# A change to a kernel

A Trainium2 kernel in Tile for eight cores. Each change is traced through the code before it is run; then its result is given, and at the end why.

## The inputs

From the reference program:

~~~python
D_MODEL = 4096
BATCH = 1
SEQ = 256
DEPTH = 1
POOL_WINDOWS = (2, 4, 8, 16)
POOL_GROUPS = 4
POOL_WIDTH = D_MODEL // 2
POOL_GROUP_DIM = POOL_WIDTH // POOL_GROUPS
HEAD_DIM = 128
N_Q_HEADS = D_MODEL // 256
N_KV_HEADS = N_Q_HEADS // 4
GQA_GROUP = N_Q_HEADS // N_KV_HEADS
NSA_WIDTH = N_Q_HEADS * HEAD_DIM
KV_WIDTH = N_KV_HEADS * HEAD_DIM
N_NSA_BRANCHES = 3
CMP_BLOCK = 32
CMP_STRIDE = 16
SLC_BLOCK = 64
SLC_TOPK = 16
WINDOW = 512
Q_BLOCK = 128
N_MERGE = 2
IN_WIDTHS = (POOL_WIDTH, POOL_WIDTH, NSA_WIDTH, NSA_WIDTH, KV_WIDTH, KV_WIDTH, KV_WIDTH, KV_WIDTH, KV_WIDTH, KV_WIDTH, N_NSA_BRANCHES * N_Q_HEADS, N_MERGE * D_MODEL)
IN_WIDTH = 2 * POOL_WIDTH + 2 * NSA_WIDTH + 6 * KV_WIDTH + N_NSA_BRANCHES * N_Q_HEADS + N_MERGE * D_MODEL
EPS = 1e-6
NEG_INF = -1e30
FORCED_SCORE = 1e6
kernel_name = 'hybrid_pool_nsa_gated_trunk'
_drawn_inputs = setup_float32
def setup_float32(seed: int = 0) -> dict:
    key = jax.random.key(0)
    ks = jax.random.split(key, 16)
    def nrm(k, shape, s):
        return jax.random.normal(k, shape, jnp.float32) * s
    return {
        'x': nrm(ks[0], (BATCH, SEQ, D_MODEL), 1.0),
        'norm_g': 1.0 + nrm(ks[1], (DEPTH, D_MODEL), 0.02),
        'w_in': nrm(ks[2], (DEPTH, D_MODEL, IN_WIDTH), D_MODEL ** -0.5),
        'merge_bias': nrm(ks[3], (DEPTH, N_MERGE, D_MODEL), 0.01),
        'pool_w': nrm(ks[4], (DEPTH, POOL_GROUPS, POOL_GROUP_DIM, POOL_GROUP_DIM), POOL_GROUP_DIM ** -0.5),
        'pool_scale': 1.0 + nrm(ks[5], (DEPTH, POOL_WIDTH), 0.1),
        'q_norm_g': 1.0 + nrm(ks[6], (DEPTH, HEAD_DIM), 0.02),
        'k_norm_g': 1.0 + nrm(ks[7], (DEPTH, N_NSA_BRANCHES, HEAD_DIM), 0.02),
        'cmp_pe': nrm(ks[8], (DEPTH, 2, CMP_BLOCK, HEAD_DIM), 0.1),
        'cmp_w1': nrm(ks[9], (DEPTH, 2, CMP_BLOCK * HEAD_DIM, HEAD_DIM), (CMP_BLOCK * HEAD_DIM) ** -0.5),
        'cmp_b1': nrm(ks[10], (DEPTH, 2, HEAD_DIM), 0.01),
        'cmp_w2': nrm(ks[11], (DEPTH, 2, HEAD_DIM, HEAD_DIM), HEAD_DIM ** -0.5),
        'w_pool_up': nrm(ks[12], (DEPTH, POOL_WIDTH, D_MODEL), POOL_WIDTH ** -0.5),
        'w_nsa_up': nrm(ks[13], (DEPTH, NSA_WIDTH, D_MODEL), NSA_WIDTH ** -0.5),
        'w_out': nrm(ks[14], (DEPTH, D_MODEL, D_MODEL), D_MODEL ** -0.5),
    }
def setup_float32(seed=0):
    import zlib
    import numpy as np
    out = dict(_drawn_inputs(seed))
    spreads = {}
    factors = {'norm_g': 6.14,
     'merge_bias': 36.201,
     'q_norm_g': 8.0,
     'k_norm_g': 8.0,
     'cmp_pe': 6.917,
     'cmp_b1': 27.772}
    for name, (base, spread) in spreads.items():
        noise = np.random.default_rng([zlib.crc32(name.encode()), seed]).standard_normal(out[name].shape)
        drawn = base * np.exp(spread * noise) if base else spread * noise
        out[name] = jnp.asarray(drawn.astype(out[name].dtype))
    for name, factor in factors.items():
        out[name] = (out[name] * factor).astype(out[name].dtype)
    return out
def setup_inputs():
    return {k: jnp.asarray(v).astype(jnp.bfloat16) for k, v in setup_float32(0).items()}
~~~

## The kernel

This version passes the check below. Parts that the changes do not touch are left out, as marked.

~~~python
from contextlib import ExitStack
import ml_dtypes
import numpy as np
from concourse import bass, mybir
F32 = mybir.dt.float32
F16 = mybir.dt.float16
ENG = mybir.EngineType
BF = mybir.dt.bfloat16
ALU = mybir.AluOpType
ACTF = mybir.ActivationFunctionType
AX = mybir.AxisListType
EPS = 1e-6
NEG = -1e30
T = 256
KT = 32
C_PU, C_PZ, C_Q, C_NZ, C_KV, C_G, C_M = 0, 2048, 4096, 6144, 8192, 11264, 11312
FA, FP = 3, 5
POOLF0 = 4 * FA * 128
def input_shard_spec():
# ... lines 20 to 26 stand in the diff
    f[:, :, 4] = (np.arange(128) >= 31)[None]
    f[:, :, 5] = 1.0
    for t in range(2):
        tok = t * 128 + p
        key = np.arange(256)[None]
        f[:, :, 6 + t * 256:6 + (t + 1) * 256] = np.where(key <= tok, key - tok, NEG)
# ... lines 33 to 38 stand in the diff
        for t in range(256):
            lo = max(t + 1 - w, 0)
            for s in range(lo, t + 1):
                a[g, s % 128, s // 128, t] += 1.0 / (t + 1 - lo)
            a[g, t % 128, t // 128, t] -= 1.0
    return f, ident, a.reshape(4, 128, 512).astype(ml_dtypes.bfloat16)
def kernel(tc, ins, outs):
    nc = tc.nc
    x = ins["x"][0]
    w_in = ins["w_in"][0]
    w_pu = ins["w_pool_up"][0]
    w_nu = ins["w_nsa_up"][0]
    w_o = ins["w_out"][0]
    out = outs[0][0]
    cf, cid, ca = const_tables()
# ... lines 54 to 70 stand in the diff
        xres = P.tile([128, 2, 512], BF, name="xres")
        gvec = P.tile([32, 128], BF, name="gvec")
        gT = P.tile([128, 32], F32, name="gT")
        vecs = P.tile([128, 128], BF, name="vecs")
        vT = P.tile([128, 128], F32, name="vT")
        ident = P.tile([128, 128], BF, name="ident")
        identf = P.tile([128, 128], F32, name="identf")
        ss = P.tile([128, 2, 8], F32, name="ss")
        rstd = P.tile([128, 2], F32, name="rstd")
        rstd_bc = P.tile([128, T], F32, name="rstd_bc")
        mh = P.tile([128, 2, FP], F32, name="mh")
        th = P.tile([128, 2, FP, T], BF, name="th")
        pg = P.tile([128, FP, 128], F32, name="pg")
# ... lines 84 to 94 stand in the diff
                with ExitStack() as st:
                    S = st.enter_context(tc.sbuf_pool(name="arm", bufs=1))
                    W = st.enter_context(tc.sbuf_pool(name="w", bufs=8))
                    TMP = st.enter_context(tc.sbuf_pool(name="tmp", bufs=2))
                    nmm = 4 if attn else 6
                    MM = st.enter_context(tc.psum_pool(name="mm", bufs=nmm))
                    MS = st.enter_context(tc.psum_pool(name="ms", bufs=8 - nmm))
                    st.enter_context(tc.manual_schedule(engines={ENG.PE, ENG.Activation, ENG.DVE, ENG.SP}))
                    def bank():
                        return MM.tile([128, 512], F32, name="mm", tag="mm")
                    def misc(dt=F32):
                        return MS.tile([128, 512 if dt == F32 else 1024], dt, name="ms", tag="ms")
                    def wtile():
                        return W.tile([128, 4096], BF, name="wt", tag="wt")
                    def chunks(n, ncol):
                        m = 4096 // ncol
                        return [(k, min(m, n - k)) for k in range(0, n, m)]
                    def rows(src, r0, nk, c0, ncol):
                        return src[r0:r0 + nk * 128, bass.ds(c0, ncol)].rearrange("(k p) c -> p k c", p=128)
                    def wload(src, r0, c0, ncol, nk):
                        v = wtile()[:, :nk * ncol].rearrange("p (k c) -> p k c", k=nk)
                        nc.sync.dma_start(out=v, in_=rows(src, r0, nk, c0, ncol))
                        return v
                    def fill(gen, n):
                        for _ in range(n):
                            if next(gen, None) is None:
                                return
# ... lines 122 to 129 stand in the diff
                    ci = 1 if attn else 0
                    loads += [(32, ins["cmp_pe"][0, ci])]
                    loads += [(4, ins["pool_scale"][0, bass.ds(h * 512, 512)].rearrange("(k p) -> k p", p=128))]
                    for m in range(2):
                        loads += [(nf, mb[m, bass.ds(f0, nf * 128)].rearrange("(k p) -> k p", p=128))]
                    r = 0
                    for n, src in loads:
                        nc.gpsimd.dma_start(out=vecs[r:r + n, :], in_=src)
                        r += n
# ... lines 139 to 156 stand in the diff
                    psv = misc(BF)
                    nc.tensor.transpose(psv[:, 0:32], gvec[:], ident[0:32, 0:32])
                    nc.vector.tensor_copy(gT[:], psv[:, 0:32])
                    def xtrans(c):
                        ps = misc(BF)
# ... lines 162 to 164 left out
                        for k in range(4):
                            kt = c * 4 + k
# ... lines 167 to 170 left out
                    def xsq(c):
                        junk = TMP.tile([128, 512], BF, name="junk", tag="junk")
                        nc.scalar.activation(junk[:], xc[c][:, 0, :], ACTF.Square, accum_out=ss[:, 0, c:c + 1])
                        junk2 = TMP.tile([128, 512], BF, name="junk2", tag="junk2")
                        nc.vector.tensor_tensor_reduce(out=junk2[:], in0=xc[c][:, 1, :], in1=xc[c][:, 1, :], scale=1.0, scalar=0.0, op0=ALU.mult, op1=ALU.add, accum_out=ss[:, 1, c:c + 1])
                    def mm_t(acc, wk, kt, nb):
                        for i in range(nb):
                            nc.tensor.matmul(acc[i // 2][:, (i % 2) * 256:(i % 2) * 256 + 256], lhsT=wk[:, i * 128:(i + 1) * 128], rhs=xgT[:, kt, :],
                                             start=(kt == 0 and i % 2 == 0), stop=(kt == 31), skip_group_check=True)
                    def mm_tok(acc, wk, kt, ncol):
                        for t in range(2):
# ... lines 182 to 188 stand in the diff
                        if c < 7:
                            xtrans(c + 1)
                            xsq(c + 1)
                        if c == 2:
                            psv = misc(BF)
                            nc.tensor.transpose(psv[:, :nv], vecs[:nv, :], ident[:nv, :nv])
                            nc.vector.tensor_copy(vT[:, :nv], psv[:, :nv])
                            nc.vector.tensor_scalar(out=mh[:, :, :nf], in0=vT[:, V_MB:V_MB + 2 * nf].rearrange("p (m f) -> p m f", m=2), scalar1=0.5, scalar2=None, op0=ALU.mult)
                        for k in range(4):
                            kt = c * 4 + k
                            (mm_t if attn else mm_tok)(acc, wc[c // 2][:, kt % 8, :], kt, 4 if attn else 512)
                    def group_t(src, src_c, ncol, post, parts=None):
                        nb = ncol // 128
                        acc = [bank() for _ in range((nb + 1) // 2)]
                        for k0, nk in chunks(32, ncol):
                            if parts is None:
                                wv = wload(src, k0 * 128, src_c, ncol, nk)
                            else:
                                wv = wtile()[:, :nk * ncol].rearrange("p (k c) -> p k c", k=nk)
# ... lines 208 to 215 left out
                    def post_z(i, ps):
                        zs = TMP.tile([128, T], F32, name="zs", tag="zs")
# ... lines 218 to 234 left out
                    def mgroups():
                        for m in range(2):
                            def post_m(i, ps, m=m):
                                ms = TMP.tile([128, T], F32, name="ms_", tag="zs")
                                nc.vector.tensor_tensor(ms[:], ps, rstd_bc[:], op=ALU.mult)
                                nc.scalar.activation(th[:, m, i, :], ms[:], ACTF.Tanh, scale=0.5, bias=mh[:, m, i:i + 1])
                            yield from group_t(w_in, C_M + m * 4096 + f0, nf * 128, post_m)
                    def hidden(ckv):
                        Mt = S.tile([128, 32, 16], BF, name="Mt")
                        cv = ckv[:].rearrange("p (n l) -> p l n", l=16)
                        for hf in range(2):
                            nc.vector.tensor_tensor(Mt[:, hf * 16:(hf + 1) * 16, 0:15], cv[:, :, hf:hf + 15],
                                                    vT[:, V_PE + hf * 16:V_PE + hf * 16 + 16].rearrange("p (l o) -> p l o", o=1).broadcast_to([128, 16, 15]), op=ALU.add)
                        return Mt
                    def hidden_mm(Mt, w1):
                        psh = misc()
                        for l in range(32):
                            nc.tensor.matmul(psh[:, 0:15], lhsT=w1[:, l, :], rhs=Mt[:, l, 0:15], start=(l == 0), stop=(l == 31))
                        hs = S.tile([128, 16], F32, name="hs")
                        nc.vector.tensor_scalar(out=hs[:, 0:15], in0=psh[:, 0:15], scalar1=vT[:, V_B1 + ci:V_B1 + ci + 1], scalar2=None, op0=ALU.add)
                        ht = S.tile([128, 16], F32, name="ht")
                        nc.scalar.activation(ht[:, 0:15], hs[:, 0:15], ACTF.Tanh, scale=0.5)
                        nc.vector.tensor_scalar(out=ht[:, 0:15], in0=ht[:, 0:15], scalar1=0.5, scalar2=0.5, op0=ALU.mult, op1=ALU.add)
                        hid = S.tile([128, 16], BF, name="hid")
                        nc.vector.tensor_tensor(hid[:, 0:15], ht[:, 0:15], hs[:, 0:15], op=ALU.mult)
                        return hid
                    def w12():
                        w1 = wtile()[:].rearrange("p (l c) -> p l c", l=32)
                        nc.sync.dma_start(out=w1, in_=ins["cmp_w1"][0, ci].rearrange("(l p) c -> p l c", p=128))
                        w2 = S.tile([128, 128], BF, name="w2")
                        nc.sync.dma_start(out=w2[:], in_=ins["cmp_w2"][0, ci])
                        return w1, w2
                    kg = S.tile([128, 3], F32, name="kg")
# ... lines 268 to 347 stand in the diff
                                K = 128 * (t + 1)
                                ps = misc()
                                v = ps[:, 0:2 * K].rearrange("p (b k) -> p b k", b=2)
                                for b in range(2):
                                    qk(v[:, b, :], j, t, kT[:, b, 0:K])
                                sbs[j, t] = v
                        def stB1(j):
# ... lines 355 to 365 left out
                        def stB2(j):
                            for t in range(2):
                                K = 128 * (t + 1)
                                sb, sums = sbs[j, t]
                                nc.vector.reciprocal(sums[:], sums[:])
                                nc.vector.tensor_tensor(sums[:], sums[:], gt[:, t, j, 1:3], op=ALU.mult)
                                pb = TMP.tile([128, 2, K], BF, name="pb", tag=f"pb{t}")
                                for b in range(2):
                                    nc.vector.tensor_scalar(out=pb[:, b, :], in0=sb[:, b, :], scalar1=sums[:, b:b + 1], scalar2=None, op0=ALU.mult)
                                sbs[j, t] = pb
                        def stC(j):
# ... lines 377 to 384 left out
                            ptb = TMP.tile([128, 1024], BF, name="ptb", tag="ptb")
                            nc.scalar.copy(ptb[:, 0:768], pt[:, 0:768])
                            nc.scalar.copy(ptb[0:15, 768:1024], pt[0:15, 768:1024])
                            sbs[j] = ptb
                        def stD(j):
                            ptb = sbs[j]
# ... lines 391 to 433 stand in the diff
                        smv = sm[:].rearrange("p (j t) -> p j t", t=2)
                        for t in range(2):
# ... lines 436 to 442 stand in the diff
                                stB2(j + 1)
# ... lines 444 to 452 stand in the diff
                        zg = group_t(w_in, h * 512 + C_PZ, 512, post_z)
                        rstd_calc(zg)
                        nc.vector.tensor_scalar(out=kg[:], in0=vT[:, V_KG:V_KG + 3], scalar1=vT[:, V_QG:V_QG + 1], scalar2=None, op0=ALU.mult)
                        sch = S.tile([128, 4], F32, name="sch")
                        nc.vector.tensor_scalar(out=sch[:], in0=vT[:, V_SC:V_SC + 4], scalar1=0.5, scalar2=None, op0=ALU.mult)
                        for t in range(2):
                            nc.scalar.activation(u[:, t, :], acc[t][:], ACTF.Copy, scale=rstd[:, t:t + 1])
                        drain(zg)
# ... lines 461 to 464 left out
                        w1, w2 = w12()
# ... lines 466 to 468 left out
                        for fb in range(4):
                            ps = misc()
# ... lines 471 to 473 left out
                            fill(kgp, 8)
                        drain(kgp)
                        Mt = hidden(ckk)
                        for ob in range(4):
                            ps = misc()
                            for k in range(4):
                                nc.tensor.matmul(ps[:, 0:256], lhsT=pw[:, k, ob * 128:(ob + 1) * 128], rhs=mT[:, k, :], start=(k == 0), stop=(k == 3))
                            nc.vector.scalar_tensor_tensor(out=mine[:, ob, :], in0=ps[:, 0:256], scalar=sch[:, ob:ob + 1], in1=sz[:, ob, :], op0=ALU.mult, op1=ALU.mult)
                        cc.remote_dma_broadcast_einops(every[:], mine[:], remote_sem=s_gp, repeat="R p a f -> S p R a f")
                        hid = hidden_mm(Mt, w1)
                        mg = mgroups()
                        fill(mg, 4)
                        psc = misc()
                        nc.tensor.matmul(psc[0:15, 0:128], lhsT=hid[:, 0:15], rhs=w2[:], start=True, stop=True)
                        kcf = S.tile([16, 128], F32, name="kcf")
# ... lines 489 to 493 left out
                        nc.vector.tensor_scalar(out=kcb[0:15, :], in0=psc[0:15, 0:128], scalar1=ks2[0:15, 1:2], scalar2=None, op0=ALU.mult)
                        fill(mg, 4)
                        pst = misc()
                        nc.tensor.transpose(pst[:, 0:15], kcb[0:15, :], identf[0:15, 0:15])
# ... lines 498 to 503 stand in the diff
                        for k0, nk in chunks(16, nf * 128):
                            v = wload(src, k0 * 128, f0, nf * 128, nk)
                            upw += [v[:, k, :] for k in range(nk)]
# ... lines 507 to 513 stand in the diff
                        for b in range(nf):
                            for kt in range(16):
                                nc.tensor.matmul(bk[b][:, 0:128], lhsT=upw[kt][:, b * 128:(b + 1) * 128], rhs=every[:, 2 * (kt // 4) + 1, kt % 4, hs_], start=(kt == 0), stop=(kt == 15))
                            nc.vector.scalar_tensor_tensor(out=pg[:, b, :], in0=th[:, 0, b, hs_], scalar=1.0, in1=bk[b][:, 0:128], op0=ALU.add, op1=ALU.mult)
                        for b in range(nf):
                            for kt in range(16):
                                nc.tensor.matmul(bk[b][:, 128:256], lhsT=upw[16 + kt][:, b * 128:(b + 1) * 128], rhs=every[:, 2 * (kt // 4), kt % 4, hs_], start=(kt == 0), stop=(kt == 15))
                            yt = TMP.tile([128, 128], F32, name="yt", tag="yt")
# ... lines 522 to 528 stand in the diff
                            if kt < 4 * FA:
                                slot, b = 2 * (kt // FA), kt % FA
                            else:
# ... lines 532 to 542 stand in the diff
~~~

## The check

Each version is built for the chip and then run in the instruction-level simulator with its race detector on. The run must end, and the outputs must be finite and agree with the reference within bounds. A version can fail by a data race, a semaphore race, a deadlock, NaN or inf, wrong values, a read of memory that it has not written, or a refusal by the build. The simulator fills memory that was never written with NaN and refuses most reads of bytes that still belong to an earlier tile. Tile gives a tile its slot at its first write; tiles of one tag take their slots in the order in which the code first writes them, while other ready work may be reordered; a deadlock over slots is found when the kernel is built.

## Change 1, to the kernel above

~~~diff
--- before.py
+++ after.py
@@ -20,7 +20,7 @@
     return {}
 def const_tables():
     p = np.arange(128)[:, None]
-    f = np.zeros((4, 128, 4 + 2 + 512 + 32 + 128), np.float32)
+    f = np.zeros((4, 128, 4 + 2 + 512 + 32 + 128 + 5), np.float32)
     for h in range(4):
         for j in range(4):
             f[h, :, j] = 2.0 ** (-8.0 * (4 * h + j + 1) / 16)
@@ -33,6 +33,9 @@
         end = np.arange(15)[None] * 16 + 31
         f[:, :, 518 + t * 16:518 + t * 16 + 15] = np.where(end <= tok, end - tok, NEG)
     f[:, :, 550:678] = np.eye(128)
+    for h in range(4):
+        for i in range(5):
+            f[h, :, 678 + i] = 1.0 if (h * 5 + i) // 4 in (1, 3) else 0.0
     ident = np.eye(128).astype(ml_dtypes.bfloat16)
     a = np.zeros((4, 128, 2, 256), np.float64)
     for g, w in enumerate((2, 4, 8, 16)):
@@ -54,17 +57,20 @@
     cf_d = nc.inline_tensor(cf, name="cf")
     cid_d = nc.inline_tensor(cid, name="cid")
     ca_d = nc.inline_tensor(ca, name="ca")
-    pid = nc.partition_id()
-    h = pid // 2
     with ExitStack() as es:
         P = es.enter_context(tc.sbuf_pool(name="main", bufs=1))
         xgT = P.tile([128, KT, T], BF, name="xgT")
         every = P.tile([128, 8, 4, T], BF, name="every")
         mine = P.tile([128, 4, T], BF, name="mine")
-        yall = [P.tile([128, 8, FP, 128], BF, name=f"yall{i}") for i in range(2)]
+        yk = P.tile([128, 2 * 8 * FP * 128], BF, name="yk")
+        yall = [yk[:, i * 5120:(i + 1) * 5120].rearrange("p (s a f) -> p s a f", s=8, a=FP) for i in range(2)]
+        kvall = yk[:].bitcast(F16).rearrange("p (s u f) -> p s u f", s=8, u=5)
+        kvunit = yk[:].bitcast(F16).rearrange("p (u f) -> p u f", u=40)
         ymine = [P.tile([128, FP, 128], BF, name=f"ymine{i}") for i in range(2)]
         osz = [(0, 0, 512), (1, 0, 256), (1, 256, 256)]
-        oall = [P.tile([128, 8, n], BF, name=f"oall{i}") for i, (_, _, n) in enumerate(osz)]
+        xo = P.tile([128, 8192], BF, name="xo")
+        xall = xo[:].rearrange("p (c t f) -> p c t f", c=8, t=2)
+        oall = [xo[:, o * 8:(o + n) * 8].rearrange("p (r f) -> p r f", r=8) for o, n in ((0, 512), (512, 256), (768, 256))]
         omine = [P.tile([128, n], BF, name=f"omine{i}") for i, (_, _, n) in enumerate(osz)]
         kcall = P.tile([128, 8, 16], F16, name="kcall")
         kcmine = P.tile([128, 16], F16, name="kcmine")
@@ -84,11 +90,27 @@
         mhalf = P.tile([128, 16], F32, name="mhalf")
         nc.vector.memset(mhalf[:], -0.5)
         nc.vector.memset(kcmine[:], 0.0)
-        with tc.collective(replica_groups=[list(range(8))], sems=8,
-                           shared_outs=[every[:], kcall[:]] + [t[:] for t in yall + oall]) as cc:
-            s_kc, s_gp, s_gn = cc.sems[0:3]
+        warm = P.tile([128, 512], BF, name="warm")
+        nc.vector.memset(warm[:], 0.0)
+        xc = [xall[:, c] for c in range(8)]
+        def xload(c):
+            nc.sync.dma_start(out=xc[c], in_=x[:, c * 512:(c + 1) * 512].rearrange("(t p) c -> p t c", p=128))
+        nc.scalar.dma_start(out=gvec[:], in_=ins["norm_g"][0, :].rearrange("(k p) -> k p", p=128))
+        nc.scalar.dma_start(out=ident[:], in_=cid_d[:, :])
+        xload(0)
+        xload(1)
+        with tc.psum_pool(name="warmp", bufs=1) as WP:
+            wps = WP.tile([128, 512], F32, name="wps")
+            for i in range(9):
+                nc.tensor.matmul(wps[:], lhsT=warm[:, 0:128], rhs=warm[:], start=True, stop=True)
+        pid = nc.partition_id()
+        h = pid // 2
+        with tc.collective(replica_groups=[list(range(8))], sems=10,
+                           shared_outs=[every[:], kcall[:], yk[:], xo[:]]) as cc:
+            s_kc, s_gp, s_kv = cc.sems[0:3]
             s_y = cc.sems[3:5]
             s_o = cc.sems[5:8]
+            s_gn = cc.sems[8:10]
             def program(attn):
                 nf = FA if attn else FP
                 f0 = h * (FA * 128) if attn else h * (FP * 128) + POOLF0
@@ -122,8 +144,6 @@
                     def drain(gen):
                         for _ in gen:
                             pass
-                    nc.scalar.dma_start(out=gvec[:], in_=ins["norm_g"][0, :].rearrange("(k p) -> k p", p=128))
-                    nc.scalar.dma_start(out=ident[:], in_=cid_d[:, :])
                     mb = ins["merge_bias"][0]
                     loads = [(1, ins["q_norm_g"][:, :]), (3, ins["k_norm_g"][0]), (2, ins["cmp_b1"][0])]
                     V_QG, V_KG, V_B1, V_PE, V_SC, V_MB = 0, 1, 4, 6, 38, 42
@@ -139,18 +159,16 @@
                     nv = r
                     nc.gpsimd.dma_start(out=identf[:], in_=cf_d[0, :, 550:678])
                     if attn:
-                        cst = S.tile([128, 550], F32, name="cst")
-                        nc.gpsimd.dma_start(out=cst[:], in_=cf_d[bass.ds(h, 1), :, 0:550].rearrange("o p c -> p (o c)"))
+                        cst = S.tile([128, 683], F32, name="cst")
+                        nc.gpsimd.dma_start(out=cst[:], in_=cf_d[bass.ds(h, 1), :, :].rearrange("o p c -> p (o c)"))
                     else:
                         am = S.tile([128, 2, 256], BF, name="am")
                         nc.gpsimd.dma_start(out=am[:].rearrange("p a b -> p (a b)"), in_=ca_d[bass.ds(h, 1), :, :].rearrange("o p c -> p (o c)"))
-                    xc, wc = [], []
+                    wc = []
                     c_first = (C_Q if attn else C_PU)
                     for c in range(8):
-                        if c % 4 == 0:
-                            xw = wtile()[:].rearrange("p (g t c) -> p g t c", g=4, t=2)
-                        nc.sync.dma_start(out=xw[:, c % 4], in_=x[:, c * 512:(c + 1) * 512].rearrange("(t p) c -> p t c", p=128))
-                        xc.append(xw[:, c % 4])
+                        if c > 1:
+                            xload(c)
                         if c % 2 == 0:
                             wc.append(wtile()[:].rearrange("p (k c) -> p k c", k=8))
                         nc.sync.dma_start(out=wc[-1][:, (c % 2) * 4:(c % 2) * 4 + 4, :], in_=rows(w_in, c * 512, 4, h * 512 + c_first, 512))
@@ -182,7 +200,7 @@
                             nc.tensor.matmul(acc[t][:, 0:ncol], lhsT=xgT[:, kt, t * 128:(t + 1) * 128], rhs=wk[:, 0:ncol], start=(kt == 0), stop=(kt == 31))
                     def half_of(acc, i):
                         return acc[i // 2][:, (i % 2) * 256:(i % 2) * 256 + 256]
-                    acc = [bank(), bank()]
+                    acc = [misc(), misc()] if attn else [bank(), bank()]
                     xtrans(0)
                     xsq(0)
                     for c in range(8):
@@ -268,80 +286,124 @@
                     if attn:
                         qh = S.tile([128, 4, T], BF, name="qh")
                         ql = S.tile([128, 4, T], BF, name="ql")
-                        sq = S.tile([128, 6, T], BF, name="sq")
+                        sq = S.tile([128, 4, T], BF, name="sq")
+                        akv = [[bank(), bank()], [misc(), misc()]]
+                        gt = S.tile([128, 2, 4, 3], F32, name="gt")
+                        kvmine = S.tile([128, 5, 2, 128], F16, name="kvmine")
+                        def kvgroup():
+                            for k0, nk in chunks(32, 652):
+                                wv = wtile()[:, :nk * 652].rearrange("p (k c) -> p k c", k=nk)
+                                nc.sync.dma_start(out=wv[:, :, 0:640], in_=rows(w_in, k0 * 128, nk, h * 640 + C_KV + 512, 640))
+                                nc.sync.dma_start(out=wv[:, :, 640:652], in_=rows(w_in, k0 * 128, nk, h * 12 + C_G, 12))
+                                for k in range(nk):
+                                    kt = k0 + k
+                                    for t in range(2):
+                                        for i, (c0, n) in enumerate(((0, 384), (384, 268))):
+                                            nc.tensor.matmul(akv[i][t][:, 0:n], lhsT=xgT[:, kt, t * 128:(t + 1) * 128], rhs=wv[:, k, c0:c0 + n], start=(kt == 0), stop=(kt == 31))
+                                    yield 1
+                        def kvp(u, t):
+                            return akv[0][t][:, u * 128:(u + 1) * 128] if u < 3 else akv[1][t][:, (u - 3) * 128:(u - 2) * 128]
                         for j in range(4):
                             a = half_of(acc, j)
                             nc.scalar.activation(sq[:, j, :], a, ACTF.Square)
                             nc.vector.tensor_copy(qh[:, j, :], a)
                             nc.vector.tensor_tensor(ql[:, j, :], a, qh[:, j, :], op=ALU.subtract)
-                        zg = group_t(w_in, h * 512 + C_NZ, 512, post_z)
-                        rstd_calc(zg)
+                        kvg = kvgroup()
+                        rstd_calc(kvg)
                         nc.vector.tensor_scalar(out=kg[:], in0=vT[:, V_KG:V_KG + 3], scalar1=vT[:, V_QG:V_QG + 1], scalar2=None, op0=ALU.mult)
+                        r2 = S.tile([128, 2], F32, name="r2")
+                        nc.vector.tensor_tensor(r2[:], rstd[:], rstd[:], op=ALU.mult)
+                        rh = S.tile([128, 2], F32, name="rh")
+                        nc.vector.tensor_scalar(out=rh[:], in0=rstd[:], scalar1=0.5, scalar2=None, op0=ALU.mult)
+                        ones = S.tile([128, 1], BF, name="ones")
+                        nc.vector.memset(ones[:], 1.0)
+                        psn = misc()
+                        for i in range(4):
+                            for t in range(2):
+                                nc.tensor.matmul(psn[:, i * 2 + t:i * 2 + t + 1], lhsT=sq[:, i, t * 128:(t + 1) * 128], rhs=ones[:], start=True, stop=True)
+                        cn = S.tile([128, 4, 2], F32, name="cn")
+                        cq = S.tile([128, 4, 2], F32, name="cq")
+                        def rms_coef(dst, ssq, tmp, n, mul):
+                            nc.vector.tensor_tensor(tmp, ssq, r2[:].rearrange("p (o b) -> p o b", o=1).broadcast_to([128, n, 2]), op=ALU.mult)
+                            nc.vector.tensor_scalar(out=tmp, in0=tmp, scalar1=1.0 / 128, scalar2=EPS, op0=ALU.mult, op1=ALU.add)
+                            nc.gpsimd.tensor_tensor(dst, tmp, mhalf[:, 0:n * 2].rearrange("p (a b) -> p a b", b=2), op=ALU.pow)
+                        rms_coef(cq[:], psn[:, 0:8].rearrange("p (a b) -> p a b", b=2), cn[:], 4, None)
+                        nc.vector.tensor_tensor(cq[:], cq[:], rstd[:].rearrange("p (o b) -> p o b", o=1).broadcast_to([128, 4, 2]), op=ALU.mult)
+                        nc.vector.tensor_scalar(out=cq[:], in0=cq[:], scalar1=128.0 ** -0.5, scalar2=None, op0=ALU.mult)
                         bias = S.tile([128, 4, 512], F32, name="bias")
                         bc = S.tile([128, 4, 32], F32, name="bc")
                         for j in range(4):
                             nc.gpsimd.tensor_scalar(out=bc[:, j, :], in0=cst[:, 518:550], scalar1=cst[:, j:j + 1], scalar2=None, op0=ALU.mult)
                             nc.gpsimd.tensor_scalar(out=bias[:, j, :], in0=cst[:, 6:518], scalar1=cst[:, j:j + 1], scalar2=None, op0=ALU.mult)
-                        drain(zg)
-                        kraw = S.tile([128, 2, T], F32, name="kraw")
-                        cvv = S.tile([128, T], BF, name="cvv")
-                        def post_kv(i, ps):
-                            if i == 0:
-                                nc.vector.tensor_tensor(cvv[:], ps, rstd_bc[:], op=ALU.mult)
+                        drain(kvg)
+                        ksq = S.tile([128, 5, 2], F32, name="ksq")
+                        for u in range(5):
+                            junk = TMP.tile([128, 512], BF, name="junk", tag="junk")
+                            nc.scalar.activation(junk[:, 0:128], kvp(u, 0), ACTF.Square, accum_out=ksq[:, u, 0:1])
+                            kcp = TMP.tile([128, T], F32, name="kcp", tag="zs")
+                            nc.vector.tensor_copy(kcp[:, 0:128], kvp(u, 1))
+                            junk2 = TMP.tile([128, 512], BF, name="junk2", tag="junk2")
+                            nc.vector.tensor_tensor_reduce(out=junk2[:, 0:128], in0=kcp[:, 0:128], in1=kcp[:, 0:128], scale=1.0, scalar=0.0, op0=ALU.mult, op1=ALU.add, accum_out=ksq[:, u, 1:2])
+                        for t in range(2):
+                            nc.scalar.activation(gt[:, t, :, :].rearrange("p a b -> p (a b)"), akv[1][t][:, 256:268], ACTF.Tanh, scale=rh[:, t:t + 1])
+                        nc.vector.tensor_scalar(out=gt[:], in0=gt[:], scalar1=0.5, scalar2=0.5, op0=ALU.mult, op1=ALU.add)
+                        kn = S.tile([128, 5, 2], F32, name="kn")
+                        ck = S.tile([128, 5, 2], F32, name="ck")
+                        rms_coef(ck[:], ksq[:], kn[:], 5, None)
+                        nc.vector.tensor_scalar(out=ck[:], in0=ck[:], scalar1=-1.0, scalar2=None, op0=ALU.add)
+                        nc.vector.tensor_tensor(ck[:], ck[:], cst[:, 678:683].rearrange("p (a o) -> p a o", o=1).broadcast_to([128, 5, 2]), op=ALU.mult)
+                        for t in range(2):
+                            nc.vector.tensor_scalar(out=ck[:, :, t], in0=ck[:, :, t], scalar1=1.0, scalar2=rstd[:, t:t + 1], op0=ALU.add, op1=ALU.mult)
+                        for u in range(5):
+                            nc.scalar.activation(kvmine[:, u, 0, :], kvp(u, 0), ACTF.Copy, scale=ck[:, u, 0:1])
+                            nc.vector.tensor_scalar(out=kvmine[:, u, 1, :], in0=kvp(u, 1), scalar1=ck[:, u, 1:2], scalar2=None, op0=ALU.mult)
+                        cc.remote_dma_broadcast_einops(kvall, kvmine[:].rearrange("p u t f -> p u (t f)"), remote_sem=s_kv, repeat="R p u f -> S p R u f")
+                        drain(group_t(w_in, h * 512 + C_NZ, 512, post_z))
+                        w1, w2 = w12()
+                        mg = mgroups()
+                        fill(mg, 4)
+                        cc.wait_inc(s_kv, 8, acquire=[kvall])
+                        cc.wait_inc(s_kc, 8, acquire=[kcall[:]])
+                        kcT = S.tile([128, 1, 16], F16, name="kcT")
+                        nc.vector.tensor_copy(kcT[:], kcall[:, bass.ds(h * 2 + 1, 1), :])
+                        kv = S.tile([128, 5, T], F16, name="kv")
+                        for p, e in ((1, 0), (3, 1), (0, 0), (2, 1), (4, 0)):
+                            g = h + 4 * p
+                            src = kvunit[:, bass.ds(g + (g // 5) * 5, 1), :].rearrange("p o f -> p (o f)")
+                            if e == 0:
+                                nc.vector.tensor_copy(kv[:, p, :], src)
                             else:
-                                nc.scalar.activation(sq[:, 3 + i, :], ps, ACTF.Square)
-                                nc.vector.tensor_copy(kraw[:, i - 1, :], ps)
-                        kvh = h * 128 + C_KV
-                        drain(group_t(w_in, None, 384, post_kv, parts=(kvh + 512, kvh + 1024, kvh + 2048)))
-                        Mt = hidden(cvv)
-                        w1, w2 = w12()
-                        accv = [bank(), bank()]
-                        def vgroup():
-                            for k0, nk in chunks(32, 268):
-                                wv = wtile()[:, :nk * 268].rearrange("p (k c) -> p k c", k=nk)
-                                for i, o in enumerate((1536, 2560)):
-                                    nc.sync.dma_start(out=wv[:, :, i * 128:(i + 1) * 128], in_=rows(w_in, k0 * 128, nk, kvh + o, 128))
-                                nc.sync.dma_start(out=wv[:, :, 256:268], in_=rows(w_in, k0 * 128, nk, h * 12 + C_G, 12))
-                                for k in range(nk):
-                                    mm_tok(accv, wv[:, k, :], k0 + k, 268)
-                                    yield 1
-                        vg = vgroup()
-                        ones = S.tile([128, 1], BF, name="ones")
-                        nc.vector.memset(ones[:], 1.0)
-                        psn = misc()
-                        for i in range(6):
-                            for t in range(2):
-                                nc.tensor.matmul(psn[:, i * 2 + t:i * 2 + t + 1], lhsT=sq[:, i, t * 128:(t + 1) * 128], rhs=ones[:], start=True, stop=True)
-                        r2 = S.tile([128, 2], F32, name="r2")
-                        nc.vector.tensor_tensor(r2[:], rstd[:], rstd[:], op=ALU.mult)
-                        cn = S.tile([128, 6, 2], F32, name="cn")
-                        nc.vector.tensor_tensor(cn[:], psn[:, 0:12].rearrange("p (a b) -> p a b", b=2), r2[:].rearrange("p (o b) -> p o b", o=1).broadcast_to([128, 6, 2]), op=ALU.mult)
-                        nc.vector.tensor_scalar(out=cn[:], in0=cn[:], scalar1=1.0 / 128, scalar2=EPS, op0=ALU.mult, op1=ALU.add)
-                        cp = S.tile([128, 6, 2], F32, name="cp")
-                        nc.gpsimd.tensor_tensor(cp[:].rearrange("p a b -> p (a b)"), cn[:].rearrange("p a b -> p (a b)"), mhalf[:, 0:12], op=ALU.pow)
-                        hid = hidden_mm(Mt, w1)
-                        fill(vg, 8)
-                        nc.vector.tensor_tensor(cp[:], cp[:], rstd[:].rearrange("p (o b) -> p o b", o=1).broadcast_to([128, 6, 2]), op=ALU.mult)
-                        kb = S.tile([128, 4, 128], F32, name="kb")
-                        for i in range(4):
-                            nc.vector.tensor_copy(kb[:, i, :], cp[:, 4 + i // 2, i % 2:i % 2 + 1].broadcast_to([128, 128]))
-                        psk = misc()
-                        for i in range(4):
-                            nc.tensor.matmul(psk[:, i * 128:(i + 1) * 128], lhsT=kb[:, i, :], rhs=identf[:], start=True, stop=True)
-                        cq = S.tile([128, 4, 2], F32, name="cq")
-                        nc.vector.tensor_scalar(out=cq[:], in0=cp[:, 0:4, :], scalar1=128.0 ** -0.5, scalar2=None, op0=ALU.mult)
-                        kT = S.tile([128, 2, T], F16, name="kT")
-                        for i in range(2):
-                            nc.vector.scalar_tensor_tensor(out=kT[:, i, :], in0=psk[:, i * 256:(i + 1) * 256], scalar=kg[:, 1 + i:2 + i], in1=kraw[:, i, :], op0=ALU.mult, op1=ALU.mult)
-                        psc = misc()
-                        nc.tensor.matmul(psc[0:15, 0:128], lhsT=hid[:, 0:15], rhs=w2[:], start=True, stop=True)
-                        vc = S.tile([16, 128], BF, name="vc")
-                        nc.vector.tensor_copy(vc[0:15, :], psc[0:15, 0:128])
-                        fill(vg, 8)
-                        mg = mgroups()
+                                nc.scalar.copy(kv[:, p, :], src)
+                        identh = S.tile([128, 128], F16, name="identh")
+                        nc.vector.tensor_copy(identh[:], ident[:])
                         def qk(ps, j, t, rhs):
                             nc.tensor.matmul(ps, lhsT=qh[:, j, t * 128:(t + 1) * 128], rhs=rhs, start=True, stop=False)
                             nc.tensor.matmul(ps, lhsT=ql[:, j, t * 128:(t + 1) * 128], rhs=rhs, start=False, stop=True)
+                        psS = misc()
+                        for j in range(4):
+                            for t in range(2):
+                                o = (j * 2 + t) * 16
+                                qk(psS[:, o:o + 15], j, t, kcT[:, 0, 0:15])
+                        pkt = misc(F16)
+                        for i, p in enumerate((1, 3, 0)):
+                            for t in range(2):
+                                nc.tensor.transpose(pkt[:, i * 256 + t * 128:i * 256 + t * 128 + 128], kv[:, p, t * 128:(t + 1) * 128], identh[:])
+                        kT = S.tile([128, 2, T], F16, name="kT")
+                        for i in range(2):
+                            nc.vector.tensor_scalar(out=kT[:, i, :], in0=pkt[:, i * 256:(i + 1) * 256], scalar1=kg[:, 1 + i:2 + i], scalar2=None, op0=ALU.mult)
+                        cvv = S.tile([128, T], BF, name="cvv")
+                        nc.scalar.copy(cvv[:], pkt[:, 512:768])
+                        sc = S.tile([128, 4, 2, 16], F32, name="sc")
+                        for j in range(4):
+                            for t in range(2):
+                                o = (j * 2 + t) * 16
+                                nc.vector.scalar_tensor_tensor(out=sc[:, j, t, 0:15], in0=psS[:, o:o + 15], scalar=cq[:, j, t:t + 1], in1=bc[:, j, t * 16:t * 16 + 15], op0=ALU.mult, op1=ALU.add)
+                        scv = sc[:].rearrange("p j t n -> p (j t) n")[:, :, 0:15]
+                        mc = S.tile([128, 8], F32, name="mc")
+                        nc.vector.tensor_reduce(out=mc[:], in_=scv, axis=AX.X, op=ALU.max)
+                        nc.vector.tensor_tensor(scv, scv, mc[:].rearrange("p (a o) -> p a o", o=1).broadcast_to([128, 8, 15]), op=ALU.subtract)
+                        nc.scalar.activation(scv, scv, ACTF.Exp)
+                        fill(mg, 6)
                         sbs = {}
                         def stA(j):
                             for t in range(2):
@@ -391,43 +453,13 @@
                             po = misc()
                             nc.tensor.matmul(po[:, 0:256], lhsT=vc[0:15, :], rhs=ptb[0:15, 768:1024], start=True, stop=False)
                             for b in range(2):
-                                nc.tensor.matmul(po[:, 0:256], lhsT=V[:, 0, b, :], rhs=ptb[:, b * 384:b * 384 + 256], start=False, stop=False)
-                                nc.tensor.matmul(po[:, 128:256], lhsT=V[:, 1, b, :], rhs=ptb[:, b * 384 + 256:b * 384 + 384], start=False, stop=(b == 1))
+                                nc.tensor.matmul(po[:, 0:256], lhsT=kv[:, 2 + 2 * b, 0:128], rhs=ptb[:, b * 384:b * 384 + 256], start=False, stop=False)
+                                nc.tensor.matmul(po[:, 128:256], lhsT=kv[:, 2 + 2 * b, 128:256], rhs=ptb[:, b * 384 + 256:b * 384 + 384], start=False, stop=(b == 1))
                             nc.vector.scalar_tensor_tensor(out=mine[:, j, :], in0=po[:, 0:256], scalar=0.5, in1=sz[:, j, :], op0=ALU.mult, op1=ALU.mult)
                         stA(0)
                         stB1(0)
-                        fill(vg, 8)
-                        drain(vg)
-                        V = S.tile([128, 2, 2, 128], BF, name="V")
-                        gt = S.tile([128, 2, 4, 3], F32, name="gt")
-                        rh = S.tile([128, 2], F32, name="rh")
-                        nc.vector.tensor_scalar(out=rh[:], in0=rstd[:], scalar1=0.5, scalar2=None, op0=ALU.mult)
-                        for t in range(2):
-                            nc.scalar.activation(gt[:, t, :, :].rearrange("p a b -> p (a b)"), accv[t][:, 256:268], ACTF.Tanh, scale=rh[:, t:t + 1])
-                        nc.vector.tensor_scalar(out=gt[:], in0=gt[:], scalar1=0.5, scalar2=0.5, op0=ALU.mult, op1=ALU.add)
-                        for t in range(2):
-                            nc.scalar.activation(V[:, t, :, :].rearrange("p a b -> p (a b)"), accv[t][:, 0:256], ACTF.Copy, scale=rstd[:, t:t + 1])
-                        cc.wait_inc(s_kc, 8, acquire=[kcall[:]])
-                        kcT = S.tile([128, 1, 16], F16, name="kcT")
-                        nc.vector.tensor_copy(kcT[:], kcall[:, bass.ds(h * 2 + 1, 1), :])
-                        stA(1)
-                        sc = S.tile([128, 4, 2, 16], F32, name="sc")
-                        psS = misc()
-                        for j in range(4):
-                            for t in range(2):
-                                o = (j * 2 + t) * 16
-                                qk(psS[:, o:o + 15], j, t, kcT[:, 0, 0:15])
-                        for j in range(4):
-                            for t in range(2):
-                                o = (j * 2 + t) * 16
-                                nc.vector.scalar_tensor_tensor(out=sc[:, j, t, 0:15], in0=psS[:, o:o + 15], scalar=cq[:, j, t:t + 1], in1=bc[:, j, t * 16:t * 16 + 15], op0=ALU.mult, op1=ALU.add)
-                        scv = sc[:].rearrange("p j t n -> p (j t) n")[:, :, 0:15]
-                        mc = S.tile([128, 8], F32, name="mc")
-                        nc.vector.tensor_reduce(out=mc[:], in_=scv, axis=AX.X, op=ALU.max)
-                        nc.vector.tensor_tensor(scv, scv, mc[:].rearrange("p (a o) -> p a o", o=1).broadcast_to([128, 8, 15]), op=ALU.subtract)
-                        nc.scalar.activation(scv, scv, ACTF.Exp)
-                        stB2(0)
-                        stB1(1)
+                        Mt = hidden(cvv)
+                        fill(mg, 4)
                         sm = S.tile([128, 8], F32, name="sm")
                         nc.vector.tensor_reduce(out=sm[:], in_=scv, axis=AX.X, op=ALU.add)
                         nc.vector.reciprocal(sm[:], sm[:])
@@ -436,7 +468,15 @@
                             nc.vector.scalar_tensor_tensor(out=smv[:, :, t], in0=smv[:, :, t], scalar=cst[:, 4 + t:5 + t], in1=gt[:, t, :, 0], op0=ALU.mult, op1=ALU.mult)
                         pcb = S.tile([128, 8, 16], BF, name="pcb")
                         nc.vector.tensor_tensor(pcb[:, :, 0:15], scv, sm[:].rearrange("p (a o) -> p a o", o=1).broadcast_to([128, 8, 15]), op=ALU.mult)
-                        fill(mg, 8)
+                        stB2(0)
+                        stA(1)
+                        stB1(1)
+                        hid = hidden_mm(Mt, w1)
+                        fill(mg, 4)
+                        psc = misc()
+                        nc.tensor.matmul(psc[0:15, 0:128], lhsT=hid[:, 0:15], rhs=w2[:], start=True, stop=True)
+                        vc = S.tile([16, 128], BF, name="vc")
+                        nc.vector.tensor_copy(vc[0:15, :], psc[0:15, 0:128])
                         for j in range(4):
                             stC(j)
                             if j < 3:
@@ -444,9 +484,10 @@
                             if j < 2:
                                 stA(j + 2)
                                 stB1(j + 2)
-                            fill(mg, 6)
+                            fill(mg, 5)
                             stD(j)
-                        cc.remote_dma_broadcast_einops(every[:], mine[:], remote_sem=s_gn, repeat="R p a f -> S p R a f")
+                            if j % 2 == 1:
+                                cc.remote_dma_broadcast_einops(every[:, :, j - 1:j + 1, :], mine[:, j - 1:j + 1, :], remote_sem=s_gn[j // 2], repeat="R p a f -> S p R a f")
                         drain(mg)
                     else:
                         u = S.tile([128, 2, 512], BF, name="u")
@@ -498,6 +539,7 @@
                         nc.vector.tensor_scalar(out=kcmine[:, 0:15], in0=pst[:, 0:15], scalar1=kg[:, 0:1], scalar2=None, op0=ALU.mult)
                         cc.remote_dma_broadcast_einops(kcall[:], kcmine[:], remote_sem=s_kc, repeat="R p f -> S p R f")
                         cc.wait_inc(s_kc, 8, acquire=[kcall[:]])
+                        cc.wait_inc(s_kv, 8, acquire=[kvall])
                         drain(mg)
                     upw = []
                     for src in (w_pu, w_nu):
@@ -507,7 +549,8 @@
                     wout = [wload(w_o, kc * 1024, pid * 512, 512, 8) for kc in range(4)]
                     nc.sync.dma_start(out=xres[:], in_=x[:, bass.ds(pid * 512, 512)].rearrange("(t p) c -> p t c", p=128))
                     cc.wait_inc(s_gp, 8, acquire=[every[:, 1::2]])
-                    cc.wait_inc(s_gn, 8, acquire=[every[:, 0::2]])
+                    for i in range(2):
+                        cc.wait_inc(s_gn[i], 8, acquire=[every[:, 0::2, 2 * i:2 * i + 2]])
                     for half in range(2):
                         hs_ = slice(half * 128, half * 128 + 128)
                         bk = [bank() for _ in range(nf)]
@@ -522,7 +565,7 @@
                             nc.vector.scalar_tensor_tensor(out=yt[:], in0=th[:, 1, b, hs_], scalar=1.0, in1=bk[b][:, 128:256], op0=ALU.add, op1=ALU.mult)
                             nc.vector.tensor_tensor(ymine[half][:, b, :], yt[:], pg[:, b, :], op=ALU.add)
                         cc.remote_dma_broadcast_einops(yall[half][:, :, 0:nf, :], ymine[half][:, 0:nf, :], remote_sem=s_y[half], repeat="R p a f -> S p R a f")
-                        cc.wait_inc(s_y[half], 16, acquire=[yall[half][:]])
+                        cc.wait_inc(s_y[half], 16, acquire=[yall[half]])
                     for oi, (half, c0, ncol) in enumerate(osz):
                         ps = bank()
                         for kt in range(32):
@@ -532,11 +575,11 @@
                                 slot, b = 2 * ((kt - 4 * FA) // FP) + 1, (kt - 4 * FA) % FP
                             nc.tensor.matmul(ps[:, 0:ncol], lhsT=yall[half][:, slot, b, :], rhs=wout[kt // 8][:, kt % 8, c0:c0 + ncol], start=(kt == 0), stop=(kt == 31))
                         nc.vector.scalar_tensor_tensor(out=omine[oi][:], in0=ps[:, 0:ncol], scalar=0.5, in1=xres[:, half, c0:c0 + ncol], op0=ALU.mult, op1=ALU.add)
-                        cc.remote_dma_broadcast_einops(oall[oi][:], omine[oi][:], remote_sem=s_o[oi], repeat="R p f -> S p R f")
-                        cc.wait_inc(s_o[oi], 16, acquire=[oall[oi][:]])
+                        cc.remote_dma_broadcast_einops(oall[oi], omine[oi][:], remote_sem=s_o[oi], repeat="R p f -> S p R f")
+                        cc.wait_inc(s_o[oi], 16, acquire=[oall[oi]])
             with tc.If(pid % 2 == 0) as cmp:
                 program(True)
             with cmp.Else():
                 program(False)
         for oi, (half, c0, ncol) in enumerate(osz):
-            nc.sync.dma_start(out=out[half * 128:half * 128 + 128, :].rearrange("p (r f) -> p r f", r=8)[:, :, c0:c0 + ncol], in_=oall[oi][:])
+            nc.sync.dma_start(out=out[half * 128:half * 128 + 128, :].rearrange("p (r f) -> p r f", r=8)[:, :, c0:c0 + ncol], in_=oall[oi])
~~~

### Trace

1. The diff, in order.
- `const_tables`: width 678 becomes 683; columns 678:683 hold a mask for `(h*5+i)//4 in (1,3)`.
- Main pool: `yk` backs `yall`, `kvall` and `kvunit`; `xo` backs `xall` and `oall`.
- Prologue: `warm`, early `xload(0)` and `xload(1)`, nine warm-up matmuls; `pid` moves down.
- Collective: 10 semaphores; `s_kv` is index 2, `s_gn` is 8:10.
- Program head: loads move out, `xc` leaves the `wt` tag, `cst` grows.
- Attention `acc` moves to tag `ms`.
- Attention body: each even core projects five KV units, normalizes and broadcasts them, then gathers its head's five.
- `stD` reads `kv`; `gn` is sent in two halves.
- Odd side: an extra `s_kv` wait.
- Tail: `s_gn[i]` waits and AP forms of `yall` and `oall`.

2. Unit arithmetic. Core `h` reads columns from `h*640 + C_KV + 512`, so unit `u` is global block g = 5h+u. Head `h`, part `p` is g = h+4p. Rank 2h stores at 10h+u, which equals g + (g//5)*5. For h=0, p=1: g=4, index 4. For h=1, p=1: g=5, index 10, rank 2. For h=3, p=4: g=19, index 34, below 40. The mask g//4 in (1,3) picks the two K parts. The indexes agree.

3. Shapes. `yk` has 10240 two-byte elements; 8·5·256 = 10240, and the two `yall` halves are 5120 each. `xo` has 8192: 8·2·512 for `xall`, and 4096+2048+2048 for `oall`. `chunks(32, 652)` gives six rows a tile (3912 of 4096), five times, then two. PSUM outputs are 384 and 268 columns, within one 512-column fp32 bank. `cst` takes all 683 columns.

4. Can the `ms` and `mm` tags deadlock? Attention has four of each. `acc` holds two `ms`, leaving two for `xtrans`. At the first `kvgroup` trip, `akv[1]` takes two `ms` while `acc` waits only for `Square`, copy and subtract, whose inputs are finished. Those reads precede the KV matmuls in code, so two slots return for `rstd_calc` and `psn`. `akv[0]` takes two `mm`; the NZ group's two accumulators fit beside it. After `kvmine`, all `akv` banks are free before `psS` and `pkt`. `rstd_calc` is partly unprinted, so its own peak is not counted. `stB1` is unprinted too. No printed wait closes a cycle.

5. New operands. `rms_coef` has VectorE read `psn`, and GpSimd sees only `tmp` and `mhalf`, both SBUF, with 8 or 10 of 16 columns. `kcp` is copied from PSUM before `tensor_tensor_reduce`, so no VectorE instruction takes two PSUM tensors; the Trainium skill's PSUM page warns that the second would read zeros. `pkt` is F16, as are its transpose input and identity. ScalarE reads `kvp(u,0)` while VectorE reads `kvp(u,1)`, in different banks.

6. Are values preserved? K gets `((coef-1)*mask+1)*rstd`: rstd·coef for K, rstd for V. `kv` is token-major; transposes give `kT`, scaled per feature by `kg`, and `cvv`. `stD` uses `kv[:, 2+2*b, ...]`, parts 2 and 4, with 128 tokens per half. `gt` uses columns 256:268. `cq` is rstd·coef/sqrt(128). F16 carries values of this size more finely than bf16.

7. Definitions before reads. `gt`, `rh`, `r2` and `cq` are written before use; `kcT` follows its `s_kc` wait. `vc` is copied after `hidden_mm` and before `stC(0)` and `stD(0)`. `w1` comes from `w12()` before `hidden_mm`. `fill(mg,...)` totals 4+6+4+4+20 = 38 of 64 trips; `drain(mg)` does the rest. Odd slots of `kvall` are never written, but no index selects one.

8. Semaphores. `s_y` expects 16 from eight senders, so each sender gives two. Four even senders give eight on `s_kv` and on each `s_gn[i]`. Every core waits on all three. Odd cores send `s_kc` before any `s_kv` wait, and even cores send `s_kv` before waiting `s_kc`, so there is no cross-core cycle.

9. Can a remote `oall` write hit live `xall`? A sender must first pass `wait_inc(s_y[half], 16)`, which includes the receiver's y. That y depends on `th`, rstd and `xgT`, hence on every x chunk read. Closed.

10. Can a remote `yall` write hit `kvall` still in use on an even core? Senders of y wait for both `s_gn`. The receiver's `gn` depends on `stD`, which needs parts 2 and 4, `kT` from 1 and 3, and `vc` from part 0. All five copies come first.

11. And on an odd core Z? An even core's KV write to Z and another core's y write to Z touch the same bytes. Z's `s_gp` broadcast precedes Z's `s_kv` wait in the code, so the sender's `s_gp` wait does not carry Z's KV arrival. The `s_gn` signals prove arrival on even cores only. The DMA page gives no completion order between transfers of one engine. Z never reads the KV values, and the long stretch of stC, stD, upload and matmul separates the sends, but no printed line orders this write pair. Whether the sender's completion is awaited inside the broadcast call is not printed.

12. Space: `yk` and `xo` match what they replace. `warm` adds 1 KiB and `cst` 20 bytes by the added columns plus 512 for the identity. `kvmine` and `kv` are 2560 bytes each, against removed `kraw` 2048, `kb` 2048, `V` 1024 and 1024 from `sq`. Growth is small.

13. `(g//5)` is a runtime division by five where printed uses divide by two; the Trainium skill does not say whether that lowers.

14. Weighing: arithmetic, slots, counts and lifetimes hold. The riskiest new access is the `yall` write over `kvall`: on even cores the `s_gn` waits close it, while on odd cores only the late `s_kv` wait stands near it. A data race there is the leading alternative; refusal of the division is next. The forecast leans to a pass, with real doubt.

Verdict before the run: it passes the check (chance of passing: 57 in 100).

### Result

The version failed with a data race.

~~~text
concourse.bass_interp.WorkerRaceCondition: Worker process crashed during simulation: 2 (exit code 1), 4 (exit code 1), 6 (exit code 1), 8 (exit code 1)
Worker 2 raised bass_rust.RaceCondition: Multi-core race on yk_100: prior op issued by core 0, current op issued by core 0 (detected on core 1)
WRITE(yk_100) without proper synchronization with prior op WRITE(yk_100) that updates collective_2_88 to 8, but this WRITE only waited on collective_2_88 >= 0.
Prior Instruction I-750 :  PL RemoteDMABroadcastHostgenTriggerAnt out=[dt.float16@yk_100_set:[[10240, 128], [1, 10240]]] in=[dt.float16@kvmine_494_set:[[1280, 128], [1, 1280]]] contiguous_bytes=2560 remote_sem=103 remote_sem_name=collective_2_88 local_sem_update=SyncUpdate(sync_type='semaphore', id=132, ant_name='DMAHOSTGEN1_88', update_mode='sem-add-imm', update_value=16, update_reg=None) src_stride_d=0 src_stride_i=262144 src_stride_j=0 dst_stride_s=2560 dst_stride_i=262144 dst_stride_j=0 dim_i=128 dim_j=1 dst_shared=False cce=0 cce_dtype=0 replica_group_size=8 port_peer_only=False  layer=ti [cut]
Current Instruction I-1596 :  PL RemoteDMABroadcastHostgenTriggerAnt wait:S[DVE_88]>=176 out=[dt.bfloat16@yk_100_set:[[10240, 128], [640, 8], [1, 384]]] in=[dt.bfloat16@ymine0_101_set:[[640, 128], [1, 384]]] contiguous_bytes=768 remote_sem=104 remote_sem_name=collective_3_88 local_sem_update=SyncUpdate(sync_type='semaphore', id=117, ant_name='DMAHOSTGEN0_88', update_mode='sem-add-imm', update_value=16, update_reg=None) src_stride_d=0 src_stride_i=262144 src_stride_j=0 dst_stride_s=1280 dst_stride_i=262144 dst_stride_j=0 dim_i=128 dim_j=1 dst_shared=False cce=0 cce_dtype=0 replica_group_size=8  [cut]
Prior Instruction Traceback:
File "kernel.py", line 581, in kernel
program(True)
File "kernel.py", line 360, in program
cc.remote_dma_broadcast_einops(kvall, kvmine[:].rearrange("p u t f -> p u (t f)"), remote_sem=s_kv, repeat="R p u f -> S p R u f")
~~~

## Trying a fix

Step 11 found it. I-750 is core 0's `kvmine` push adding to core 1's `s_kv` (collective_2_88); I-1596 is core 0's `ymine[0]` push over the same `yk` bytes, ordered after 0 of that count. Odd cores' `s_gp` sends must follow their `s_kv` count of 8.

~~~diff
--- before.py
+++ after.py
@@ -521,4 +521,5 @@
                                 nc.tensor.matmul(ps[:, 0:256], lhsT=pw[:, k, ob * 128:(ob + 1) * 128], rhs=mT[:, k, :], start=(k == 0), stop=(k == 3))
                             nc.vector.scalar_tensor_tensor(out=mine[:, ob, :], in0=ps[:, 0:256], scalar=sch[:, ob:ob + 1], in1=sz[:, ob, :], op0=ALU.mult, op1=ALU.mult)
+                        cc.wait_inc(s_kv, 8, acquire=[kvall], block_collective=True)
                         cc.remote_dma_broadcast_einops(every[:], mine[:], remote_sem=s_gp, repeat="R p a f -> S p R a f")
                         hid = hidden_mm(Mt, w1)
@@ -540,5 +541,4 @@
                         cc.remote_dma_broadcast_einops(kcall[:], kcmine[:], remote_sem=s_kc, repeat="R p f -> S p R f")
                         cc.wait_inc(s_kc, 8, acquire=[kcall[:]])
-                        cc.wait_inc(s_kv, 8, acquire=[kvall])
                         drain(mg)
                     upw = []
~~~

The Pool wait holds each odd core's `s_gp` push until all four KV pushes have landed there, and every y sender needs `s_gp`. Even cores push KV before needing any remote data, so no cycle forms. The total on `s_kv` stays 8, and no space is added. Remaining risks are whether the blocking form combines with `acquire`, and an error in values or in the `xo` overlay that the race hid. Chance of passing: 77 in 100.

The patched version passed the check.

The run confirms that an `s_kv` count of 8 ahead of the odd cores' `s_gp` push closes the race; the patched version was not run on a chip. It cures the fault and keeps the shared `yk`. The blocking wait also holds the odd cores' later `s_kc` push, which needed no such order. "Odd cores' `s_gp` sends must follow" is too strong: another signal sent after the KV arrival, and awaited by every y sender, would also serve.

## Why change 1 failed

The rule is that a sender whose write overlaps an earlier remote write needs proof that the earlier one has landed at that receiver. The default form of `cc.wait_inc` executes nothing and delays its own core's later accesses to the acquired buffer. With `block_collective=True` it is a real wait on Pool that holds later sends. Before the change `yall` had its own tiles and no KV was sent.

The DMA page says a semaphore write lands after every earlier write of its SDMA engine. A sender's own `s_gn` increments therefore likely follow its KV writes, if the engines match; not run. Nothing printed shows harm on a chip, and nothing printed rules it out; the failing run shows only the checker's objection.

The trace in hindsight. Step 11 found the pair: "no printed line orders this write pair". Step 14 then overrode it with "The forecast leans to a pass". The assumption was that a long stretch of work, or an unseen wait inside the broadcast call, might order the writes. Elapsed time is not a wait.

Step 8's "Every core waits on all three" fails where it matters for `s_kv` on odd cores: the call only declares, and nothing there touches those bytes before the tail's use of `yall`. Step 14's claim that "lifetimes hold" is false for the `yk` bytes on odd cores.

Step 10 holds, since even cores' `gn` depends on the KV copies. Step 13's doubt about `g // 5` is settled: the failing version built and reached simulation, and the patched version keeps that line and passes. The counts in steps 2, 3, 8 and 12 recount correctly.

To carry over. When a change lets two remote broadcasts share a buffer, check for each receiver that a signal reaching the second sender depends on an instruction there that really waited for the first arrival. A declared `wait_inc`, in its default form and with no access of the buffer before that signal is sent, is no such instruction.
